# Transformer block with adaptive modulation, gated recurrence, differential attention and feed-forward

A Trainium2 kernel in Tile, and a series of changes to it. Each change is traced through the code, then its result is given.

The kernel computes one block for 512 tokens of width 1024: modulated normalisation, a gated linear recurrence beside differential attention, a gated output projection, and a squared-ReLU feed-forward part. Most weights stream by DMA through three slots of tag "w"; ScalarE and VectorE split the float32 operands of `mm3` into a high and a low part, and `mm3` adds three matmuls into a PSUM bank. Python generators interleave the head loop with the recurrence, projection and gate work listed in `PLAN`. The second feed-forward matrix is applied in four quarters, each with seven block products instead of eight, using sums of `w_ff2` blocks. Tiles come from tagged pools with fixed slot counts, and tracked reads and writes of each tile give the semaphore waits; the pool `mix` is closed before the feed-forward pool `ff` opens.

## The inputs

The reference program's inputs, by name, type and shape:

~~~text
x: float32 [1, 512, 1024]
c: float32 [1, 1024]
positions: int32 [1, 512]
w_ada: float32 [1, 1024, 6144]
b_ada: float32 [1, 6144]
w_in: float32 [1, 1024, 7168]
conv_w: float32 [1, 4, 1024]
conv_b: float32 [1, 1024]
rglru_wa: float32 [1, 8, 128, 128]
rglru_ba: float32 [1, 1024]
rglru_wx: float32 [1, 8, 128, 128]
rglru_bx: float32 [1, 1024]
rglru_lambda: float32 [1, 1024]
q_norm_gain: float32 [1, 64]
k_norm_gain: float32 [1, 64]
lambda_q1: float32 [1, 64]
lambda_k1: float32 [1, 64]
lambda_q2: float32 [1, 64]
lambda_k2: float32 [1, 64]
subln_gain: float32 [1, 128]
w_proj_rnn: float32 [1, 1024, 1024]
w_proj_attn: float32 [1, 1024, 1024]
w_out: float32 [1, 1024, 1024]
w_ff1: float32 [1, 1024, 4096]
w_ff2: float32 [1, 4096, 1024]
~~~

## The kernel

This version passes the check below. Parts that the changes do not touch are left out, as marked.

~~~python
import math
import numpy as np
import concourse.bass as bass
import concourse.tile as tile
from concourse import mybir
from concourse.masks import make_identity, make_causal_mask
F32 = mybir.dt.float32
F32R = mybir.dt.float32r
BF16 = mybir.dt.bfloat16
I32 = mybir.dt.int32
AF = mybir.ActivationFunctionType
ALU = mybir.AluOpType
AX = mybir.AxisListType
P = 128
S = 512
D = 1024
KC = D // P
TB = S // P
NH = 8
EPS = 1e-6
LAM_INIT = 0.8 - 0.6 * math.exp(-0.3 * 0)
PLAN = ("g0/s0 s1/g1 g2/g3 s2/s3/q1 s4 g4 t1/s5 g5/s6 q2 s7 v1 g6/t2 p0/g7/p1 p2/p3/q3 p4/p5/p6/t3/"
        "p7/m0/m1 m2/m3/m4/m5/m6 m7")
UNITS = [4.25, 5.25, 6.0, 6.75, 5.75, 5.25, 1.75, 5.5]
STEPS = 14
OUT_AT = 2
QT0 = 1
ADA = (2, 4)
HP = 130
TABLES = 4
DV0, DV1 = (0,), (0,)
NWARM, NWARM2 = 2, 1
RSQRT_MAGIC = 0x5F3759DF
V_CW, V_CB, V_BA, V_BX, V_LAM, V_BADA, V_SUB = 0, 32, 40, 48, 56, 64, 112
N_VEC = 113
def build(tc, out, x, xT_in, c, pos, vecs, reps, ada, w_xr, w_xr7, w_qk, w_v, w_gr, w_gm, w_lru,
# ... lines 37 to 39 left out
    with ExitStack() as es:
        const = es.enter_context(tc.tile_pool(name="const", bufs=1))
        wpool = es.enter_context(tc.tile_pool(name="w", bufs=3))
        big = es.enter_context(tc.tile_pool(name="big", bufs=1))
        tmp = es.enter_context(tc.tile_pool(name="tmp", bufs=1))
        psum = es.enter_context(tc.tile_pool(name="ps", bufs=1, space=bass.MemoryType.PSUM))
        mix_es = ExitStack()
        mix = mix_es.enter_context(tc.tile_pool(name="mix", bufs=1))
        B_Q, B_Y, B_M, B_H, B_V, B_T, B_A, B_R = 12, 24, 8, 16, 8, 4, 6, 5
        def slot(tag, bufs, name, dt=F32):
            return (big if tag in "mh" else mix).tile([P, S], dt, name=name, tag=tag, bufs=bufs)
        def t_(name, dt=F32, tag="t"):
            return (tmp if tag == "t" else mix).tile([P, S], dt, name=name, tag=tag,
                                                     bufs=dict(t=B_T, a=B_A, r=B_R)[tag])
        def tiny(name, n, dt=F32):
            return tmp.tile([P, n], dt, name=name, tag=f"s{n}", bufs=4 if n >= 32 else 12)
        def bank(name, tag="mm", bufs=4, dt=F32):
            return psum.tile([P, S], dt, name=name, tag=tag, bufs=bufs)
        def rsqrt(dst, src, n, mul, eps, name):
            eng = nc.vector
            v = tiny(name + "v", n)
            eng.tensor_scalar(v, src, mul, eps, op0=ALU.mult, op1=ALU.add)
            y = tiny(name + "y0", n, I32)
            eng.tensor_scalar(y, v.bitcast(I32), -0.5, float(RSQRT_MAGIC), op0=ALU.mult, op1=ALU.add)
            y = y.bitcast(F32)
            for it in range(3):
                a = tiny(f"{name}a{it}", n)
                eng.tensor_tensor(a, y, y, op=ALU.mult)
                b = tiny(f"{name}b{it}", n)
                y2 = dst if it == 2 else tiny(f"{name}y{it + 1}", n)
                eng.scalar_tensor_tensor(b, a, -0.5, v, op0=ALU.mult, op1=ALU.mult)
                eng.scalar_tensor_tensor(y2, b, 1.5, y, op0=ALU.add, op1=ALU.mult)
                y = y2
        def after(later, earlier):
            tc.add_manual_dep(later.ins, earlier.ins.name,
                              mybir.DependencyInfo(mybir.DependencyClass.NoSync, mybir.DependencyReason.DATA),
                              reason="activation tables")
        def f32(t):
            return t.bitcast(F32)
        n_unit = [0]
        last_wh = [None]
        def load_w(src, n=1024):
            u = n_unit[0]
            n_unit[0] += 1
            w = wpool.tile([P, 1024], F32, name=f"w{u}", tag="w", bufs=3)
            nc.sync.dma_start(w[:, :n], src)
            wh = wpool.tile([P, 1024], F32R, name=f"wh{u}", tag="wh", bufs=2)
            wl = wpool.tile([P, 1024], F32R, name=f"wl{u}", tag="wl", bufs=2)
            with tc.high_priority(HP):
                i_w = nc.scalar.copy(wh[:, :n], w[:, :n])
                nc.vector.tensor_tensor(wl[:, :n], w[:, :n], f32(wh)[:, :n], op=ALU.subtract)
            last_wh[0] = i_w
            return wh, wl
        def mm3(ps, lh, ll, rh, rl, first, last, more=False):
            nc.tensor.matmul(ps, lh, rh, start=first, stop=False, skip_group_check=more)
            nc.tensor.matmul(ps, lh, rl, start=False, stop=False, skip_group_check=more)
            nc.tensor.matmul(ps, ll, rh, start=False, stop=last, skip_group_check=more)
        def project(src, act, name):
            wh, wl = load_w(src)
            ps = bank(name)
            for k in range(KC):
                c0 = slice(k * P, (k + 1) * P)
                mm3(ps, wh[:, c0], wl[:, c0], act[k][0], act[k][1], k == 0, k == KC - 1)
            return ps
        def split_l(dst, src, h):
            return nc.vector.tensor_tensor(dst, src, f32(h), op=ALU.subtract)
# ... lines 106 to 112 left out
        vec = const.tile([P, N_VEC], F32, name="vec")
        nc.sync.dma_start(vec, vecs)
        ones = const.tile([P, P], F32, name="ones")
        nc.vector.memset(ones, 1.0)
        eps_t = const.tile([P, 1], F32, name="eps_t")
        nc.vector.memset(eps_t, EPS)
        ident = const.tile([P, P], F32, name="ident")
        make_identity(nc, ident)
        mask = const.tile([P, S], BF16, name="mask")
        nc.vector.memset(mask, 0.0)
        make_causal_mask(nc, mask[:, S - P:], 1e30)
        cb = const.tile([P, D], F32, name="cb")
# ... lines 125 to 130 left out
        bada = const.tile([P, 48], F32, name="bada")
# ... lines 132 to 135 left out
        mod = const.tile([P, 48], F32, name="mod")
        def ada_chunk(j, k):
            col = j * 8 + k
            w = wpool.tile([P, D], F32, name=f"ada{col}", tag="w", bufs=3)
            nc.sync.dma_start(w, ada[j, k])
            nc.vector.tensor_tensor_reduce(w, w, cb, 1.0, bada[:, col:col + 1], op0=ALU.mult,
                                           op1=ALU.add, accum_out=mod[:, col:col + 1])
        def ada_halves(j, k, prev=None):
            col = j * 8 + k
            start = bada[:, col:col + 1]
            for i in range(2):
                w = slot("q", B_Q, f"ada{col}_{i}")
                cols = slice(i * S, (i + 1) * S)
                nc.sync.dma_start(w, ada[j, k][:, cols])
                end = mod[:, col:col + 1] if i else tiny(f"adah{col}", 1)
                i_ = nc.vector.tensor_tensor_reduce(w, w, cb[:, cols], 1.0, start, op0=ALU.mult,
                                                    op1=ALU.add, accum_out=end)
                start = end
                if prev is not None:
                    after(i_, prev)
        def mcol(j, k):
            return mod[:, j * 8 + k:j * 8 + k + 1]
        ss = const.tile([P, TB], F32, name="ss")
        ssj = const.tile([P, TB, 2], F32, name="ssj")
# ... lines 160 to 167 left out
        def warm_pe(i, prev=None):
            m = nc.tensor.matmul(bank(f"warm{i}", "o", 1), ones, xt[TB - 1][1], start=True, stop=True)
            if prev is not None:
                after(m, prev)
# ... lines 172 to 174 left out
        rs = const.tile([P, TB], F32, name="rs")
# ... lines 176 to 182 left out
        def bcast_cols(src, name, *where):
            dg = t_(name + "d")
            nc.vector.tensor_tensor(dg.rearrange("p (a b) -> p a b", b=P),
                                    ident[:, None, :].to_broadcast([P, TB, P]),
                                    src[:, :, None].to_broadcast([P, TB, P]), op=ALU.mult)
            pb = bank(name, *where)
            nc.tensor.matmul(pb, ones, dg, start=True, stop=True)
            return pb
        def scale_x(j, cols, dve, p_act=None):
            last = None
            for i in range(TB):
                t = xt[i][j][:, cols]
                if i in dve:
                    last = nc.vector.tensor_scalar(t, t, rs[:, i:i + 1], None, op0=ALU.mult)
                else:
                    i_ = nc.scalar.activation(t, t, AF.Copy, scale=rs[:, i:i + 1])
                    if p_act is not None:
                        after(i_, p_act)
            return last
        first_dve = scale_x(0, slice(0, P), (0, 2))
        ada_halves(0, 0, first_dve)
        NK = 7
# ... lines 205 to 235 left out
        rep = mix.tile([P, 6, 64], F32, name="rep", tag="a", bufs=B_A)
        nc.sync.dma_start(rep, reps)
        pos_i = const.tile([P, TB], I32, name="pos_i")
# ... lines 239 to 246 left out
        def vtiny(name, n=8):
            return const.tile([P, n], F32, name=name)
# ... lines 249 to 269 left out
        lam2 = const.tile([P, 2], F32, name="lam2")
# ... lines 271 to 275 left out
        lame = const.tile([P, 2], F32, name="lame")
        nc.scalar.activation(lame, lam2, AF.Exp)
        nlam = const.tile([P, 1], F32, name="nlam")
        nc.vector.tensor_tensor(nlam, lame[:, 1:2], lame[:, 0:1], op=ALU.subtract)
        nc.vector.tensor_scalar(nlam, nlam, -LAM_INIT, None, op0=ALU.add)
        sg = const.tile([P, 1], F32, name="sg")
        i_ = nc.vector.tensor_scalar(sg, vec[:, V_SUB:V_SUB + 1], 1.0 - LAM_INIT, None, op0=ALU.mult)
        inv_freq = (np.float32(10000.0) ** (-np.arange(0, 64, 2, dtype=np.float32) / np.float32(64))).astype(np.float32)
        posf = const.tile([P, TB], F32, name="posf")
        after(nc.vector.tensor_copy(posf, pos_i), split0[TABLES])
        R = [P, TB, 32]
        def rtile(name):
            return mix.tile(R, F32, name=name, tag="a", bufs=B_A)
# ... lines 289 to 303 left out
        PI = 3.1415925
        nc.vector.tensor_scalar(ang, ang, PI, -PI, op0=ALU.min, op1=ALU.max)
        half_pi = const.tile([P, 1], F32, name="half_pi")
# ... lines 307 to 312 left out
        ct = const.tile([P, TB, 2, 64], F32, name="ct")
        st = const.tile([P, TB, 2, 64], F32, name="st")
# ... lines 315 to 326 left out
        def evac_xr(n, ps):
            t = slot("m", B_M, f"xrs{n}")
            nc.scalar.copy(t, ps)
            return t
        def lru_weights():
            wg = []
            for j in range(2):
                w = wpool.tile([P, 1024], F32, name=f"wg{j}", tag="w", bufs=3)
                nc.sync.dma_start(w, w_lru[j])
                halves = []
                for i in range(2):
                    wh = slot("v", B_V, f"wgh{j}_{i}", F32R)
                    wl = slot("v", B_V, f"wgl{j}_{i}", F32R)
                    nc.scalar.copy(wh, w[:, i * S:(i + 1) * S])
                    split_l(wl, w[:, i * S:(i + 1) * S], wh)
                    halves.append((wh, wl))
                wg.append(halves)
            return wg
        vcol = lambda base, n: vec[:, base + n:base + n + 1]
        def conv(n):
            cw = lambda j: vec[:, V_CW + n * 4 + j:V_CW + n * 4 + j + 1]
            xc = slot("y", B_Y, f"xc{n}")
            nc.scalar.activation(xc, xr[n], AF.Identity, bias=vcol(V_CB, n), scale=cw(3))
            for sft in (1, 2, 3):
                nc.vector.scalar_tensor_tensor(xc[:, sft:], xr[n][:, :S - sft], cw(3 - sft), xc[:, sft:],
                                               op0=ALU.mult, op1=ALU.add)
            return xc
        def gates(n, xc, prev):
            xh = t_(f"xch{n}", F32R)
            nc.scalar.copy(xh, xc)
            xl = t_(f"xcl{n}", F32R)
            split_l(xl, xc, xh)
            c0 = slice(n % 4 * P, (n % 4 + 1) * P)
            pg = [bank(f"pg{j}_{n}", "sc", 2) for j in range(2)]
            for j in range(2):
                mm3(pg[j], wg[j][n // 4][0][:, c0], wg[j][n // 4][1][:, c0], xh, xl, True, True)
            r = slot("y", B_Y, f"r{n}")
            after(nc.scalar.activation(r, pg[0], AF.Sigmoid, bias=vcol(V_BA, n)), prev)
            ig = t_(f"ig{n}", tag="a")
            after(nc.scalar.activation(ig, pg[1], AF.Sigmoid, bias=vcol(V_BX, n)), prev)
            nc.vector.tensor_tensor(xc, ig, xc, op=ALU.mult)
            th = slot("m", B_M, f"th{n}")
            last = nc.scalar.activation(th, r, AF.Tanh, scale=sp4[:, n:n + 1])
            return r, xc, th, last
        def lru_sqrt(n, u, th, prev):
            i = nc.scalar.activation(th, th, AF.Sqrt)
            after(i, prev)
            nc.vector.tensor_tensor(u, u, th, op=ALU.mult)
            return i
        def lru_scan(n, a, u, prev):
            after(nc.scalar.activation(a, a, AF.Exp, scale=sp8[:, n:n + 1]), prev)
            nc.vector.scalar_tensor_tensor(u, a, 1.0, u, op0=ALU.add, op1=ALU.mult)
            nc.vector.tensor_tensor_scan(u, a, u, 0.0, op0=ALU.mult, op1=ALU.add)
            return u
        def gelu_block(n):
            ps = project(w_gr[n], h, f"gr{n}")
            g = slot("y", B_Y, f"gel{n}")
            return g, nc.scalar.activation(g, ps, AF.Gelu_apprx_tanh)
        def y_rnn(n, hs, g):
            nc.vector.tensor_tensor(hs, hs, g, op=ALU.mult)
            yh = slot("y", B_Y, f"yh{n}", F32R)
            nc.scalar.copy(yh, hs)
            yl = slot("y", B_Y, f"yl{n}", F32R)
            split_l(yl, hs, yh)
            return yh, yl
        def run(gen):
            while True:
                try:
                    next(gen)
                except StopIteration as e:
                    return e.value
        def token_major(srcs, name):
            pss = [bank(f"{name}{t}") for t in range(TB)]
            for u in range(4):
                wh, wl = load_w(srcs[u])
                for t in range(TB):
                    tc0 = slice(t * P, (t + 1) * P)
                    for k2 in range(2):
                        k = 2 * u + k2
                        c0 = slice(k2 * S, (k2 + 1) * S)
                        mm3(pss[t], h[k][0][:, tc0], h[k][1][:, tc0], wh[:, c0], wl[:, c0],
                            k == 0, k == KC - 1)
                yield
            return pss
        def v_half(hf):
            pss = yield from token_major(w_v[hf], f"v{hf}_")
            vs = []
            for t in range(TB):
                v = slot("v", B_V, f"vs{hf}_{t}")
                nc.scalar.copy(v, pss[t])
                vs.append(v)
            return vs
        def qk_quarter(qt):
            pss = yield from token_major(w_qk[qt], f"qk{qt}_")
            s2 = tiny(f"qs{qt}", 32)
            rot = []
            v4 = lambda t: t.rearrange("p (m g d) -> p m g d", m=2, g=4)
            g8 = lambda t: t.rearrange("p (a b) -> p a b", b=64)
            for t in range(TB):
                raw = t_(f"raw{qt}_{t}", tag="r")
                nc.scalar.copy(raw, pss[t])
                rot.append(raw)
            for t in range(TB):
                raw = rot[t]
                sqt = t_(f"qsq{qt}_{t}", tag="r")
                nc.scalar.activation(sqt, raw, AF.Square)
                nc.vector.tensor_reduce(s2[:, t * 8:t * 8 + 8], g8(sqt), axis=AX.X, op=ALU.add)
                r4, s4 = v4(raw), v4(sqt)
                for hf in range(2):
                    a, b = slice(hf * 32, hf * 32 + 32), slice(32 - hf * 32, 64 - hf * 32)
                    nc.vector.tensor_tensor(s4[:, :, :, a], r4[:, :, :, b],
                                            st[:, t, :, None, a].to_broadcast([P, 2, 4, 32]), op=ALU.mult)
                nc.vector.tensor_tensor(r4, r4, ct[:, t, :, None, :].to_broadcast([P, 2, 4, 64]), op=ALU.mult)
                nc.vector.tensor_tensor(raw, raw, sqt, op=ALU.add)
            rq = tiny(f"rq{qt}", 32)
            rsqrt(rq, s2, 32, 1.0 / 64, EPS, f"rq{qt}")
            for t in range(TB):
                nc.vector.tensor_tensor(g8(rot[t]), g8(rot[t]),
                                        rq[:, t * 8:t * 8 + 8, None].to_broadcast([P, 8, 64]), op=ALU.mult)
            return rot
        def qk_transpose(qt, rot):
            res = []
            half = [slice(0, 64), slice(64, 128)]
            for j in (0, 2, 1, 3):
                pt = bank(f"qT{qt}_{j}", "tp", 1)
                for t in range(TB):
                    nc.tensor.transpose(pt[:, t * P:(t + 1) * P], rot[t][:, j * P:(j + 1) * P], ident)
                th = t_(f"qh{qt}_{j}", F32R)
                nc.scalar.copy(th, pt)
                tl = t_(f"ql{qt}_{j}", F32R)
                split_l(tl, pt, th)
                for m in range(2):
                    if j < 2:
                        st_ = slot("q", B_Q, f"qs{qt}_{j}_{m}", F32R)
                        nc.sync.dma_start(f32(st_)[half[0]], f32(th)[half[m]])
                        nc.sync.dma_start(f32(st_)[half[1]], f32(tl)[half[m]])
                        res.append(st_)
                    else:
                        pair = []
                        for x_, nm_ in ((th, "kh"), (tl, "kl")):
                            st_ = slot("q", B_Q, f"{nm_}{qt}_{j}_{m}", F32R)
                            nc.sync.dma_start(f32(st_)[half[0]], f32(x_)[half[m]])
                            nc.sync.dma_start(f32(st_)[half[1]], f32(x_)[half[m]])
                            pair.append(st_)
                        res.append(pair)
            return [((res[0], res[1]), (res[2], res[3])), ((res[4], res[5]), (res[6], res[7]))]
        def att(name, dt=F32):
            return t_(name, dt, "a")
        def softmax_step(hd, q, k, i, rr):
            n = (i + 1) * P
            nn = max(n, 256)
            qc = slice(i * P, (i + 1) * P)
            sums = tiny(f"sm{hd}_{i}", 2)
            es_ = []
            ps = [bank(f"sc{hd}_{i}_{m}", "sc", 2) for m in range(2)]
# ... lines 482 to 484 left out
            for m in range(2):
# ... lines 486 to 489 left out
                nc.scalar.activation(e[:, :n], e[:, :n], AF.Exp, bias=nm, scale=-1.0,
                                     accum_out=sums[:, m:m + 1])
                es_.append(e)
            rc = rr[:, 2 * i:2 * i + 2]
            nc.vector.reciprocal(rc, sums)
            cc = tiny(f"cc{hd}_{i}", 1)
            nc.vector.scalar_tensor_tensor(cc, sums[:, 0:1], nlam, rc[:, 1:2], op0=ALU.mult, op1=ALU.mult)
            nc.vector.scalar_tensor_tensor(es_[0][:, :n], es_[1][:, :n], cc, es_[0][:, :n],
                                           op0=ALU.mult, op1=ALU.add)
            return es_[0]
        def weights_t(hd, a, i):
            n = (i + 1) * P
            pt = bank(f"aT{hd}_{i}", "tp", 1)
            for j in range(i + 1):
                nc.tensor.transpose(pt[:, j * P:(j + 1) * P], a[:, j * P:(j + 1) * P], ident)
            aT = att(f"aTs{hd}_{i}")
            if i % 2:
                nc.scalar.copy(aT[:, :n], pt[:, :n])
            else:
                nc.vector.tensor_copy(aT[:, :n], pt[:, :n])
            return aT
        def value_step(aT, i, v, vc, po):
            n = (i + 1) * P
            for j in range(i + 1):
                nc.tensor.matmul(po[:, i * P:n], aT[:, j * P:(j + 1) * P], v[j][:, vc * P:(vc + 1) * P],
                                 start=(j == 0), stop=(j == i))
        def head_norm(hd, po, rr):
            o1 = t_(f"o1{hd}")
            os_ = tiny(f"os{hd}", 4)
            nc.scalar.copy(o1, po)
            osq = t_(f"osq{hd}")
            for t in range(TB):
                nc.scalar.activation(osq[:, t * P:(t + 1) * P], o1[:, t * P:(t + 1) * P], AF.Square,
# ... lines 523 to 533 left out
        def head_out(hd, o1):
            pt = bank(f"yT{hd}", "tp", 1)
            for t in range(TB):
                nc.tensor.transpose(pt[:, t * P:(t + 1) * P], o1[:, t * P:(t + 1) * P], ident)
            yh = slot("y", B_Y, f"yah{hd}", F32R)
            nc.scalar.activation(yh, pt, AF.Copy, scale=sg)
            yl = slot("y", B_Y, f"yal{hd}", F32R)
            nc.vector.scalar_tensor_tensor(yl, pt, sg, f32(yh), op0=ALU.mult, op1=ALU.subtract)
            return yh, yl
        xr = [evac_xr(n, xr_ps[n]) for n in range(NK)]
        xr.append(evac_xr(NK, project(w_xr7, h, "xr7")))
        wg = lru_weights()
        qk0 = run(qk_quarter(0))
        gel, xcs = [], []
        for n in range(KC):
            gel.append(gelu_block(n))
            xcs.append(conv(n))
        lg = []
        gv = v_half(0)
        for n in range(KC):
            if n % 2 == 0:
                next(gv)
            lg.append(gates(n, xcs[n], gel[-1][1]))
            if n == QT0:
                qk0 = qk_transpose(0, qk0)
        v0 = run(gv)
        sqs = [lru_sqrt(n, lg[n][1], lg[n][2], lg[-1][3]) for n in range(KC)]
        y_att = [None] * NH
        th0, m0, th1 = [], [], []
        qks, vs = {0: qk0}, {0: v0}
        yr = []
        def gate(n, th):
            ps = project(w_gm[n], h, f"gm{n}")
            nc.scalar.activation(th, ps, AF.Tanh, scale=0.5)
            return th
        def gate0(n):
            th0.append(gate(n, slot("m", B_M, f"m0_{n}")))
        def proj_rnn(n):
            pp = project(w_pr[n], yr, f"pr{n}")
            nc.vector.scalar_tensor_tensor(th0[n], th0[n], 1.0, pp, op0=ALU.add, op1=ALU.mult)
            m0.append(th0[n])
        def fill():
            rot = {}
            for group in PLAN.split("/"):
                for op in group.split():
                    o, n = op[0], int(op[1:])
                    if o == "g":
                        gate0(n)
                    elif o == "s":
                        hs = lru_scan(n, lg[n][0], lg[n][1], sqs[-1])
                        yr.append(y_rnn(n, hs, gel[n][0]))
                    elif o == "q":
                        rot[n] = yield from qk_quarter(n)
                    elif o == "t":
                        qks[n] = qk_transpose(n, rot.pop(n))
                    elif o == "v":
                        vs[n] = yield from v_half(n)
                    elif o == "p":
                        proj_rnn(n)
                        ada_chunk(ADA[0], n)
                    elif o == "m":
                        th1.append(gate(KC + n, slot("y", B_Y, f"thg{KC + n}")))
                        ada_chunk(ADA[1], n)
                if o not in "qv":
                    yield
        def heads():
            todo, out_ = [], None
            for hd in range(NH):
                while hd // 2 not in qks or hd // 4 not in vs:
                    yield "need"
                q, k = qks[hd // 2][hd % 2]
                rr = tiny(f"rr{hd}", 8)
                po = None
                for i in range(TB):
                    a = softmax_step(hd, q, k, i, rr)
                    yield hd
                    if i == 0:
                        po = bank(f"po{hd}", "o", 1)
                    if i == OUT_AT and out_ is not None:
                        y_att[hd - 1] = head_out(hd - 1, out_)
                    for d in todo:
                        d()
                        yield hd
                    aT = []
                    todo = [lambda hd=hd, a=a, i=i, aT=aT: aT.append(weights_t(hd, a, i)),
                            lambda i=i, aT=aT, hd=hd, po=po: value_step(aT[0], i, vs[hd // 4], hd % 4, po)]
                for d in todo:
                    d()
                    yield hd
                todo = []
                out_ = head_norm(hd, po, rr)
                yield hd
            y_att[NH - 1] = head_out(NH - 1, out_)
        fl = fill()
        cost = 0.0
        for hd in heads():
            if hd == "need":
                next(fl, None)
                continue
            cost += UNITS[hd] / STEPS
            while cost > 0:
                next(fl, None)
                cost -= 1.0
        for _ in fl:
            pass
        mg = []
        for n in range(KC):
            pp = project(w_pa[n], y_att, f"pa{n}")
            ada_chunk(3, n)
            th = t_(f"mg{n}")
            nc.vector.scalar_tensor_tensor(th, th1[n], 1.0, pp, op0=ALU.add, op1=ALU.mult)
            nc.vector.tensor_tensor(th, th, m0[n], op=ALU.add)
            mh = slot("y", B_Y, f"mh{n}", F32R)
            nc.scalar.copy(mh, th)
            ml = slot("q", B_Q, f"ml{n}", F32R)
            split_l(ml, th, mh)
            mg.append((mh, ml))
        g1h = const.tile([P, 8], F32, name="g1h")
        nc.vector.tensor_scalar(g1h, mod[:, 16:24], 0.5, None, op0=ALU.mult)
        x1, hu = [], []
        acc = t_("acc", tag="a")
        for n in range(KC):
            po = project(w_out[n], mg, f"wo{n}")
            xo = t_(f"xo{n}", tag="r")
            nc.sync.dma_start(xo, xT_in[n])
            t = slot("m", B_M, f"x1_{n}")
            nc.vector.scalar_tensor_tensor(t, po, g1h[:, n:n + 1], xo, op0=ALU.mult, op1=ALU.add)
            x1.append(t)
            if n == 0:
                nc.scalar.activation(acc, t, AF.Square)
            else:
                s = t_(f"sq1_{n}")
                nc.scalar.activation(s, t, AF.Square)
                nc.vector.tensor_tensor(acc, acc, s, op=ALU.add)
            uh = slot("y", B_Y, f"huh{n}", F32R)
            nc.scalar.activation(uh, t, AF.Copy, scale=mcol(4, n))
            ul = slot("y", B_Y, f"hul{n}", F32R)
            nc.vector.scalar_tensor_tensor(ul, t, mcol(4, n), f32(uh), op0=ALU.mult, op1=ALU.subtract)
            hu.append((uh, ul))
        shf = const.tile([P, 8, 2], F32R, name="shf")
        nc.vector.tensor_copy(shf[:, :, 0:1], mod[:, 24:32, None])
        nc.vector.tensor_tensor(shf[:, :, 1:2], mod[:, 24:32, None], f32(shf)[:, :, 0:1], op=ALU.subtract)
        pss = bank("ss2", "tp", 1)
        for t in range(TB):
            nc.tensor.matmul(pss[:, 2 * t:2 * t + 2], acc[:, t * P:(t + 1) * P], ones[:, 0:2], start=True, stop=True)
        rs2 = tiny("rs2", 4)
        rsqrt(rs2, pss[:, 0:2 * TB:2], 4, 1.0 / D, EPS, "r2")
        rb2p = bcast_cols(rs2, "rb2", "sc", 2)
        rb2 = t_("rb2s")
        nc.scalar.copy(rb2, rb2p)
        NU = 2
        early = []
        pcs = bank("shift2w", "o", 1)
        for n in range(NU):
            wh, wl = load_w(w_ff1[0, n])
            ps = bank(f"f1e{n}")
            for k in range(KC):
                c0 = slice(k * P, (k + 1) * P)
                mm3(ps, wh[:, c0], wl[:, c0], hu[k][0], hu[k][1], k == 0, k == KC - 1)
            for k in range(KC):
                c0 = slice(k * P, (k + 1) * P)
                nc.tensor.matmul(pcs[:, 2 * n:2 * n + 2], wh[:, c0], shf[:, k], start=k == 0, stop=False)
                nc.tensor.matmul(pcs[:, 2 * n:2 * n + 2], wl[:, c0], shf[:, k], start=False, stop=k == KC - 1)
            early.append(ps)
        shw = const.tile([P, NU], F32, name="shw")
        nc.vector.tensor_reduce(shw, pcs[:, :2 * NU].rearrange("p (a b) -> p a b", b=2), axis=AX.X, op=ALU.add)
        h2 = []
        for k in range(KC):
            t = t_(f"h2f{k}")
            nc.vector.scalar_tensor_tensor(t, x1[k], mcol(4, k), rb2p, op0=ALU.mult, op1=ALU.mult)
            hh = slot("h", B_H, f"h2h{k}", F32R)
            nc.scalar.activation(hh, t, AF.Identity, bias=mcol(3, k))
            hl = slot("h", B_H, f"h2l{k}", F32R)
            nc.vector.scalar_tensor_tensor(hl, t, mcol(3, k), f32(hh), op0=ALU.add, op1=ALU.subtract)
            h2.append((hh, hl))
        mix_es.close()
        ff = es.enter_context(tc.tile_pool(name="ff", bufs=1))
        C = [[[ff.tile([P, S], F32, name=f"C{r}{c}{t}", tag="c", bufs=8) for t in range(2)]
              for c in range(2)] for r in range(2)]
        H2 = S // 2
        def hidden_relu(qd, n, dst):
            if qd == 0 and n < NU:
                nc.vector.tensor_tensor(dst, early[n], rb2, op=ALU.mult)
                nc.scalar.activation(dst, dst, AF.Relu, bias=shw[:, n:n + 1])
            else:
                ps = project(w_ff1[qd, n], h2, f"f1_{qd}_{n}")
                nc.scalar.activation(dst, ps, AF.Relu)
        def hidden(qd, ahead):
            raw = [ff.tile([P, 4, S], F32, name=f"r2_{qd}_{c}", tag="raw", bufs=2) for c in range(2)]
            for n in range(KC):
                rl = raw[n // 4][:, n % 4, :]
                if n < len(ahead):
                    nc.scalar.activation(rl, ahead[n], AF.Square)
                else:
                    hidden_relu(qd, n, rl)
                    nc.scalar.activation(rl, rl, AF.Square)
            return raw
        def out_product(qd, raw, beside):
            A = [[raw[k][:, :, r * H2:(r + 1) * H2] for k in range(2)] for r in range(2)]
            B = {}
            def get_b(k, c):
                if (k, c) not in B:
                    B[k, c] = []
                    for hf in range(2):
                        b = ff.tile([P, 4, 2 * P], F32, name=f"b{qd}_{k}{c}{hf}", tag="b", bufs=8)
                        k0 = (4 * k + 2 * hf) * P
                        nc.sync.dma_start(b, w_ff2[qd, 4 * c:4 * c + 4, :, k0:k0 + 2 * P].rearrange("n p f -> p n f"))
                        B[k, c].append(b)
                return B[k, c]
            def split_a(src, name, parts=1):
                ah = ff.tile([P, 4, H2], F32R, name=f"{name}h{qd}", tag="ah", bufs=3)
                al = ff.tile([P, 4, H2], F32R, name=f"{name}l{qd}", tag="al", bufs=3)
                for i in range(parts):
                    q = slice(i * 4 // parts, (i + 1) * 4 // parts)
                    nc.scalar.copy(ah[:, q], src[:, q])
                    split_l(al[:, q], src[:, q], ah[:, q])
                return ah, al
            def split_b(b, name, odd):
                v = b.rearrange("p n (k f) -> p k n f", f=P)
                if odd:
                    wh = wpool.tile([P, 1024], F32R, name=f"{name}h", tag="wh", bufs=2)
                    wl = wpool.tile([P, 1024], F32R, name=f"{name}l", tag="wl", bufs=2)
                else:
                    wh = ff.tile([P, 1024], F32R, name=f"{name}h", tag="bh", bufs=2)
                    wl = ff.tile([P, 1024], F32R, name=f"{name}l", tag="bl", bufs=2)
# ... lines 759 to 765 left out
            def add_c(r, c, ps, sign):
                for t in range(2):
                    dst = C[r][c][t]
                    if qd == 0 and (r, c, t) not in seen:
                        seen.add((r, c, t))
                        nc.scalar.activation(dst, ps[t], AF.Copy, scale=float(sign))
                    else:
                        nc.vector.tensor_tensor(dst, dst, ps[t], op=ALU.add if sign > 0 else ALU.subtract)
            def product(name, a, bs, ps, first):
                fs = [split_b(b, f"{name}_{qd}_{i}", i) for i, b in enumerate(bs)]
                for hf in range(2):
                    for t in range(2):
                        for kk in range(2):
                            k = 2 * hf + kk
                            ts = slice(t * P, (t + 1) * P)
                            mm3(ps[t], a[0][:, k, ts], a[1][:, k, ts], fs[hf][0][:, kk], fs[hf][1][:, kk],
                                first and k == 0, k == 3, not first)
            def last_product(a, bs):
                fs = [split_b(b, f"pl_{i}", i) for i, b in enumerate(bs)]
                for n in range(4):
                    ps = bank(f"pl{n}")[:, :H2]
                    fc = slice(n * P, (n + 1) * P)
                    for k in range(4):
                        wh, wl = (w[:, k % 2, fc] for w in fs[k // 2])
                        mm3(ps, wh, wl, a[0][:, k], a[1][:, k], k == 0, k == 3)
                    cols = slice(H2, S)
                    nc.vector.scalar_tensor_tensor(x1[n][:, cols], ps, mcol(5, n), x1[n][:, cols],
                                                   op0=ALU.mult, op1=ALU.add)
                    nc.sync.dma_start(out[n][:, cols], x1[n][:, cols])
            def sums(dsts, srcs):
                with tc.high_priority(HP):
                    for d, s_ in zip(dsts, srcs):
                        nc.vector.tensor_tensor(d, d, s_, op=ALU.add)
            X = [bank(f"X{qd}_{t}", "sc", 2) for t in range(2)]
            b11 = get_b(0, 0)
            product("p1", split_a(A[0][0], "a11", 2), b11, X, True)
            sx = ff.tile([P, 4, H2], F32, name=f"sx{qd}", tag="sx", bufs=1)
            with tc.high_priority(HP):
                for i in range(2):
                    q = slice(2 * i, 2 * i + 2)
                    nc.vector.tensor_tensor(sx[:, q], A[1][0][:, q], A[1][1][:, q], op=ALU.subtract)
                s1 = split_a(sx, "s1", 2)
            add_c(0, 0, X, 1)
            def second():
                a12 = split_a(A[0][1], "a12", 2)
                Y = [bank(f"Y{qd}_{t}") for t in range(2)]
                product("p2", a12, get_b(1, 0), Y, True)
                add_c(0, 0, Y, 1)
            if qd == 3:
                second()
            b12 = get_b(0, 1)
            sums(b11, b12)
            Z = [bank(f"Z{qd}_{t}") for t in range(2)]
            product("p5", s1, b11, Z, True)
            beside()
            with tc.high_priority(HP):
                nc.vector.tensor_tensor(sx, sx, A[0][0], op=ALU.subtract)
                s2 = split_a(sx, "s2")
            add_c(1, 1, Z, 1)
            b22 = get_b(1, 1)
            sums(b11, b22)
            product("p6", s2, b11, X, False)
            beside()
            with tc.high_priority(HP):
                nc.vector.tensor_tensor(sx, sx, A[0][1], op=ALU.add)
                s4 = split_a(sx, "s4")
            add_c(0, 1, X, -1)
            product("p3", s4, b22, Z, False)
            nc.vector.tensor_tensor(A[0][0], A[0][0], A[1][0], op=ALU.subtract)
            s3 = split_a(A[0][0], "s3")
            add_c(0, 1, Z, 1)
            sums(b12, b22)
            product("p7", s3, b12, X, False)
            add_c(1, 1, X, -1)
            if qd < 3:
                second()
            a22 = split_a(A[1][1], "a22")
            sums(b11, get_b(1, 0))
            if qd < 3:
                product("p4", a22, b11, X, False)
                add_c(1, 0, X, 1)
                return
            add_c(1, 0, X, 1)
            for n in range(4):
                finish(n, 0, 2)
            for n in range(4):
                finish(n, 2, 4, False)
            for n in range(4, KC):
                finish(n, 0, 4)
            last_product(a22, b11)
        n_fin = [0]
        def finish(n, t0, t1, store=True):
            pt = bank(f"cT{n}_{t0}", *(("tp", 1), ("o", 1))[n_fin[0] % 2])
            n_fin[0] += 1
            for t in range(t0, t1):
                nc.tensor.transpose(pt[:, t * P:(t + 1) * P], C[t // 2][n // 4][t % 2][:, n % 4 * P:(n % 4 + 1) * P],
                                    ident)
            cols = slice(t0 * P, t1 * P)
            nc.vector.scalar_tensor_tensor(x1[n][:, cols], pt[:, cols], mcol(5, n), x1[n][:, cols],
                                           op0=ALU.mult, op1=ALU.add)
            if store:
                nc.sync.dma_start(out[n][:, cols], x1[n][:, cols])
        ahead = []
        for qd in range(4):
            raw = hidden(qd, ahead)
            if qd == 0:
                for n in range(KC):
                    ada_chunk(5, n)
            ahead = []
            def beside():
                if qd < 3:
                    ahead.append(t_(f"ahead{qd + 1}_{len(ahead)}"))
                    hidden_relu(qd + 1, len(ahead) - 1, ahead[-1])
            beside()
            out_product(qd, raw, beside)
def layout(inputs):
    f = {k: np.asarray(v) for k, v in inputs.items()}
    con = np.ascontiguousarray
    def blocks(w):
        kk, nn = w.shape
        return con(w.reshape(kk // P, P, nn // P, P).transpose(2, 1, 0, 3)).reshape(nn // P, P, kk)
    def rows2(w):
        return con(w.reshape(4, 2, P, S).transpose(0, 2, 1, 3)).reshape(4, P, 2 * S)
# ... lines 889 to 892 left out
    vecs = np.concatenate([
        f["conv_w"][0].reshape(4, KC, P).transpose(2, 1, 0).reshape(P, 32),
        feat(f["conv_b"][0]), feat(f["rglru_ba"][0]), feat(f["rglru_bx"][0]), feat(f["rglru_lambda"][0]),
        feat(f["b_ada"][0]), f["subln_gain"][0][:, None]], axis=1)
    reps = np.stack([f[n][0] for n in ("q_norm_gain", "k_norm_gain", "lambda_q1", "lambda_k1",
                                       "lambda_q2", "lambda_k2")])
    lru = lambda w: w[0].transpose(1, 0, 2).reshape(P, D)
    ff2 = f["w_ff2"][0]
    return {
        "x": con(f["x"].reshape(TB, P, D)),
        "xT_in": con(f["x"][0].T).reshape(KC, P, S),
        "c": con(f["c"]),
        "pos": con(f["positions"].reshape(TB, P).T),
        "vecs": con(vecs),
        "reps": con(np.broadcast_to(reps, (P, 6, 64))),
        "ada": con(f["w_ada"][0].T).reshape(6, KC, P, D),
        "w_xr": con(xr[:, :7 * P]).reshape(KC, P, 7 * P),
        "w_xr7": blocks(xr[:, 7 * P:])[0],
        "w_qk": np.stack([rows2(np.concatenate([q[:, t * 256:t * 256 + 256], k[:, t * 256:t * 256 + 256]], axis=1))
# ... lines 912 to 918 left out
        "w_out": blocks(f["w_out"][0]),
        "w_ff1": blocks(f["w_ff1"][0]).reshape(4, KC, P, D),
        "w_ff2": np.stack([blocks(ff2[t * D:(t + 1) * D]) for t in range(4)]),
    }
def kernel(**inputs):
    import concourse.bacc as bacc
    from concourse.bass_utils import run_bass_kernel_spmd
    nc = bacc.Bacc("TRN2", target_bir_lowering=False, num_devices=1)
    arrays, args = {}, {}
    for name, a in layout(inputs).items():
        arrays[f"in_{name}"] = a
        args[name] = nc.dram_tensor(f"in_{name}", a.shape, mybir.dt.from_np(a.dtype), kind="ExternalInput").ap()
    out = nc.dram_tensor("out_dram", (KC, P, S), F32, kind="ExternalOutput").ap()
# ... lines 932 to 937 left out
~~~

## The check

Each version is built for the chip and then run in the instruction-level simulator with its race detector on. The run must end, and the outputs must be finite and agree with the reference within bounds. A version can fail by a data race (a PSUM bank conflict among them), a semaphore race, a deadlock, NaN or inf, wrong values, a read of memory that it has not written, or a refusal by the build. The simulator fills memory that was never written with NaN and refuses most reads of bytes that still belong to an earlier tile. Tile gives a tile its slot at its first write; tiles of one tag take their slots in the order in which the code first writes them, while other ready work may be reordered; a deadlock over slots is found when the kernel is built.

## Change 1, to the kernel above

This one passes the check and is taken as given; a later change starts from it.

~~~diff
--- before.py
+++ after.py
@@ -731,15 +731,32 @@
         def out_product(qd, raw, beside):
             A = [[raw[k][:, :, r * H2:(r + 1) * H2] for k in range(2)] for r in range(2)]
             B = {}
+            def src_b(k, c, hf):
+                k0 = (4 * k + 2 * hf) * P
+                return w_ff2[qd, 4 * c:4 * c + 4, :, k0:k0 + 2 * P].rearrange("n p f -> p n f")
+            def load_b(name, *parts):
+                res = []
+                for hf in range(2):
+                    b = ff.tile([P, 4, 2 * P], F32, name=f"b{qd}_{name}{hf}", tag="b", bufs=8)
+                    nc.sync.dma_start(b, src_b(*parts[0], hf))
+                    for p_ in parts[1:]:
+                        nc.gpsimd.dma_start(b, src_b(*p_, hf), accum_op=ALU.add)
+                    res.append(b)
+                return res
             def get_b(k, c):
                 if (k, c) not in B:
-                    B[k, c] = []
-                    for hf in range(2):
-                        b = ff.tile([P, 4, 2 * P], F32, name=f"b{qd}_{k}{c}{hf}", tag="b", bufs=8)
-                        k0 = (4 * k + 2 * hf) * P
-                        nc.sync.dma_start(b, w_ff2[qd, 4 * c:4 * c + 4, :, k0:k0 + 2 * P].rearrange("n p f -> p n f"))
-                        B[k, c].append(b)
+                    B[k, c] = load_b(f"{k}{c}", (k, c))
                 return B[k, c]
+            by_dma = qd == 3
+            def b_sum(name, acc, k, c, *parts):
+                if not by_dma:
+                    sums(acc, get_b(k, c))
+                    return acc
+                if acc is None:
+                    return load_b(name, *parts, (k, c))
+                for hf, b in enumerate(acc):
+                    nc.gpsimd.dma_start(b, src_b(k, c, hf), accum_op=ALU.add)
+                return acc
             def split_a(src, name, parts=1):
                 ah = ff.tile([P, 4, H2], F32R, name=f"{name}h{qd}", tag="ah", bufs=3)
                 al = ff.tile([P, 4, H2], F32R, name=f"{name}l{qd}", tag="al", bufs=3)
~~~

## Change 2, to the kernel above

~~~diff
--- before.py
+++ after.py
@@ -543,11 +543,18 @@
         xr = [evac_xr(n, xr_ps[n]) for n in range(NK)]
         xr.append(evac_xr(NK, project(w_xr7, h, "xr7")))
         wg = lru_weights()
-        qk0 = run(qk_quarter(0))
+        qk0 = qk_quarter(0)
+        for n in range(4):
+            next(qk0)
+            for i in range(2):
+                ada_halves(ADA[0], 2 * n + i)
+        qk0 = run(qk0)
         gel, xcs = [], []
         for n in range(KC):
             gel.append(gelu_block(n))
             xcs.append(conv(n))
+            if n >= 4:
+                ada_halves(ADA[1], n - 4)
         lg = []
         gv = v_half(0)
         for n in range(KC):
~~~

The change steps `qk_quarter(0)` by hand and issues `ada_halves` for all of `ADA[0]` and four columns of `ADA[1]` early, while the `ada_chunk` calls in `fill` remain. Two things are to be checked: whether `mod` columns computed twice hold the same values at every read, and whether the half tiles release their slots of tag "q" before `qk_transpose` needs them.

`ADA` is `(2, 4)`. The hand-stepped loop gives `2 * n + i` = 0 to 7, columns 16 to 23 of `mod`; `n - 4` gives columns 32 to 35. Each call sums 512 products from `bada`, then 512 more from that partial result. `PLAN` still holds `p0` to `p7` and `m0` to `m7`, so `ada_chunk` rewrites columns 16 to 23 and 32 to 39 with the same sum taken over 1024 products. The readers, `g1h` and `mcol(4, n)`, stand after `for _ in fl:`. The tracked write-after-write and read-after-write put them behind `ada_chunk`, so each read sees its value.

Twelve calls write 24 half tiles through the 12 slots of tag "q". A half is filled by its DMA and last used by its own `tensor_tensor_reduce`, which needs `cb` and `start`, both from earlier code; the partial results have 12 slots of tag "s1". Four `next(qk0)` calls match the `yield` in `for u in range(4):`, and `run` fetches the returned `rot`. So all 12 slots come back for the 12 tiles of `qk_transpose`.

Verdict: it passes the check.

Result: the version passed the check.

## Change 3, on top of change 1

~~~diff
--- before.py
+++ after.py
@@ -727,6 +727,8 @@
                 else:
                     hidden_relu(qd, n, rl)
                     nc.scalar.activation(rl, rl, AF.Square)
+                if qd in (1, 2) and n >= 4:
+                    ada_chunk(5, 4 * (qd - 1) + n - 4)
             return raw
         def out_product(qd, raw, beside):
             A = [[raw[k][:, :, r * H2:(r + 1) * H2] for k in range(2)] for r in range(2)]
@@ -830,36 +832,34 @@
                 add_c(0, 0, Y, 1)
             if qd == 3:
                 second()
-            b12 = get_b(0, 1)
-            sums(b11, b12)
+            t1 = b_sum("t1", None if by_dma else b11, 0, 1, (0, 0))
             Z = [bank(f"Z{qd}_{t}") for t in range(2)]
-            product("p5", s1, b11, Z, True)
+            product("p5", s1, t1, Z, True)
             beside()
             with tc.high_priority(HP):
                 nc.vector.tensor_tensor(sx, sx, A[0][0], op=ALU.subtract)
                 s2 = split_a(sx, "s2")
             add_c(1, 1, Z, 1)
-            b22 = get_b(1, 1)
-            sums(b11, b22)
-            product("p6", s2, b11, X, False)
+            t2 = b_sum("t2", None if by_dma else t1, 1, 1, (0, 0), (0, 1))
+            product("p6", s2, t2, X, False)
             beside()
             with tc.high_priority(HP):
                 nc.vector.tensor_tensor(sx, sx, A[0][1], op=ALU.add)
                 s4 = split_a(sx, "s4")
             add_c(0, 1, X, -1)
-            product("p3", s4, b22, Z, False)
+            product("p3", s4, get_b(1, 1), Z, False)
             nc.vector.tensor_tensor(A[0][0], A[0][0], A[1][0], op=ALU.subtract)
             s3 = split_a(A[0][0], "s3")
             add_c(0, 1, Z, 1)
-            sums(b12, b22)
-            product("p7", s3, b12, X, False)
+            t3 = b_sum("t3", None if by_dma else get_b(0, 1), 1, 1, (0, 1))
+            product("p7", s3, t3, X, False)
             add_c(1, 1, X, -1)
             if qd < 3:
                 second()
             a22 = split_a(A[1][1], "a22")
-            sums(b11, get_b(1, 0))
+            t4 = b_sum("t4", t2, 1, 0)
             if qd < 3:
-                product("p4", a22, b11, X, False)
+                product("p4", a22, t4, X, False)
                 add_c(1, 0, X, 1)
                 return
             add_c(1, 0, X, 1)
@@ -869,7 +869,7 @@
                 finish(n, 2, 4, False)
             for n in range(4, KC):
                 finish(n, 0, 4)
-            last_product(a22, b11)
+            last_product(a22, t4)
         n_fin = [0]
         def finish(n, t0, t1, store=True):
             pt = bank(f"cT{n}_{t0}", *(("tp", 1), ("o", 1))[n_fin[0] % 2])
@@ -885,9 +885,6 @@
         ahead = []
         for qd in range(4):
             raw = hidden(qd, ahead)
-            if qd == 0:
-                for n in range(KC):
-                    ada_chunk(5, n)
             ahead = []
             def beside():
                 if qd < 3:
~~~

The change forms the last quarter's `w_ff2` block sums by accumulating DMAs through `b_sum`, and moves the `ada_chunk(5, ...)` calls into `hidden` for quarters 1 and 2. Two things are to be checked: whether `t1` to `t4` hold the required sums, with slots of tag "b" and ordered accumulations, and whether all eight columns are written before `finish` and `last_product` read them.

For `qd` 0 to 2, `b_sum` runs `sums(acc, get_b(k, c))` on the same tiles: `b11` gains blocks (0,1), (1,1) and (1,0), and block (0,1) gains (1,1). In quarter 3, `load_b` builds `t1` = (0,0)+(0,1), `t2` = (0,0)+(0,1)+(1,1) and `t3` = (0,1)+(1,1); `t4` adds (1,0) into `t2` after `p6` has read it. The Trainium skill's DMA page puts accumulation on GpSimd and asks for a wait on the earlier DMA's semaphore; each accumulate writes a tile that the DMA before it wrote, so the tracked dependence supplies that wait. Block (0,0), block (1,0), `t1` and `t2` fill the eight slots of tag "b". Block (1,1) and `t3` need four more, and (0,0) ends with `p1`, (1,0) with `p2`, so both pairs return from earlier code.

`4 * (qd - 1) + n - 4` with `n` 4 to 7 gives 0 to 3 in quarter 1 and 4 to 7 in quarter 2: columns 40 to 47. `finish` and `last_product` stand behind the `return` under `if qd < 3:`, hence in quarter 3, after both.

Verdict: it passes the check.

Result: the version passed the check.

## Change 4, on top of change 3

~~~diff
--- before.py
+++ after.py
@@ -451,9 +451,10 @@
                 pt = bank(f"qT{qt}_{j}", "tp", 1)
                 for t in range(TB):
                     nc.tensor.transpose(pt[:, t * P:(t + 1) * P], rot[t][:, j * P:(j + 1) * P], ident)
-                th = t_(f"qh{qt}_{j}", F32R)
+                tag = "t" if qt else "a"
+                th = t_(f"qh{qt}_{j}", F32R, tag)
                 nc.scalar.copy(th, pt)
-                tl = t_(f"ql{qt}_{j}", F32R)
+                tl = t_(f"ql{qt}_{j}", F32R, tag)
                 split_l(tl, pt, th)
                 for m in range(2):
                     if j < 2:
@@ -543,17 +544,27 @@
         xr = [evac_xr(n, xr_ps[n]) for n in range(NK)]
         xr.append(evac_xr(NK, project(w_xr7, h, "xr7")))
         wg = lru_weights()
-        qk0 = run(qk_quarter(0))
+        qk0 = qk_quarter(0)
+        for n in range(4):
+            next(qk0)
+            for i in range(2):
+                ada_halves(ADA[0], 2 * n + i)
+        qk0 = run(qk0)
         gel, xcs = [], []
         for n in range(KC):
             gel.append(gelu_block(n))
             xcs.append(conv(n))
+            if n >= 4:
+                ada_halves(ADA[1], n - 4)
         lg = []
         gv = v_half(0)
         for n in range(KC):
             if n % 2 == 0:
                 next(gv)
             lg.append(gates(n, xcs[n], gel[-1][1]))
+            if n == 0:
+                for i in range(4, KC):
+                    ada_halves(ADA[1], i)
             if n == QT0:
                 qk0 = qk_transpose(0, qk0)
         v0 = run(gv)
@@ -590,10 +601,8 @@
                         vs[n] = yield from v_half(n)
                     elif o == "p":
                         proj_rnn(n)
-                        ada_chunk(ADA[0], n)
                     elif o == "m":
                         th1.append(gate(KC + n, slot("y", B_Y, f"thg{KC + n}")))
-                        ada_chunk(ADA[1], n)
                 if o not in "qv":
                     yield
         def heads():
~~~

The change computes all `ADA` columns early with `ada_halves`, drops their `ada_chunk` calls from `fill`, and puts the `th` and `tl` of `qk_transpose(0, ...)` under tag "a". Two things are to be checked: whether each `mod` column of both `ADA` groups is written before its readers, and whether tags "a" and "q" supply slots in code order without a circular wait.

`ada_halves(ADA[0], 2 * n + i)` covers `k` = 0 to 7, columns 16 to 23. For `ADA[1]`, `n - 4` covers `k` = 0 to 3 and `range(4, KC)` covers 4 to 7, columns 32 to 39. The second half of each call writes `mod[:, col:col + 1]`. The readers are `mod[:, 16:24]` in `g1h` and `mcol(4, n)` in the `w_out` and `h2` loops, all later in the code and ordered behind these writes by the tracked dependence on `mod`.

Sixteen calls pass 32 half tiles through the 12 slots of tag "q". Each is released by its own reduce, which reads `cb` and `start` and no later tile, so the slots return for the 2 + 4 + 2 + 4 = 12 tiles of `qk_transpose(0, qk0)`. In tag "a" the order is `ig0`, `ig1`, eight `th` and `tl` tiles, `ig2`. `ig` ends with the multiply into `xc`; `th` and `tl` end with their DMAs into "q". Those need `pt`, `rot` and "q" slots, all supplied by earlier code, so the waits for six slots point backwards.

Verdict: it passes the check.

Result: the version passed the check.

## Change 5, to the kernel above

~~~diff
--- before.py
+++ after.py
@@ -451,9 +451,10 @@
                 pt = bank(f"qT{qt}_{j}", "tp", 1)
                 for t in range(TB):
                     nc.tensor.transpose(pt[:, t * P:(t + 1) * P], rot[t][:, j * P:(j + 1) * P], ident)
-                th = t_(f"qh{qt}_{j}", F32R)
+                tag = "t" if qt else "a"
+                th = t_(f"qh{qt}_{j}", F32R, tag)
                 nc.scalar.copy(th, pt)
-                tl = t_(f"ql{qt}_{j}", F32R)
+                tl = t_(f"ql{qt}_{j}", F32R, tag)
                 split_l(tl, pt, th)
                 for m in range(2):
                     if j < 2:
~~~

The change allocates the `th` and `tl` tiles of `qk_transpose` under tag "a" for quarter 0 and leaves them under tag "t" for the others. Two things are to be checked: whether the eight tiles pass through the six slots of tag "a" between `ig` and the `att` tiles without a circular wait, and whether their DMAs into tag "q" finish before each slot's reuse.

`qk_transpose(0, qk0)` is called after `gates` for `n` = 0 and 1, so around this call the tiles of tag "a" are first written in the order `ig0`, `ig1`, then `th` and `tl` for `j` = 0, 2, 1, 3, then `ig2`, and much later the `att` tiles. `ig` is released by `nc.vector.tensor_tensor(xc, ig, xc, op=ALU.mult)`. `th` needs the bank `pt`, `tl` needs `pt` and `th`, and `pt` needs `rot`; all precede it in code. The seventh and eighth tiles, for `j` = 3, wait for two of six slots whose holders need nothing of `j` = 3, and `ig2` waits behind them without feeding them.

For `j` < 2 each of `th` and `tl` is read by two DMAs, for the other two by four. Their targets are 2 + 4 + 2 + 4 = 12 tiles for the 12 slots of tag "q", so no target waits for another of this call. The Trainium skill's DMA page counts a DMA as landed at its full increment; the tracked release of `th` and `tl` waits for that, so a slot's next writer follows the copies.

Verdict: it passes the check.

Result: the version passed the check.

## Change 6, to the kernel above

~~~diff
--- before.py
+++ after.py
@@ -868,9 +868,6 @@
         ahead = []
         for qd in range(4):
             raw = hidden(qd, ahead)
-            if qd == 0:
-                for n in range(KC):
-                    ada_chunk(5, n)
             ahead = []
             def beside():
                 if qd < 3:
~~~

The change removes the loop that calls `ada_chunk(5, n)` for every `n` after `hidden` in quarter 0. Two things are to be checked: whether columns 40 to 47 of `mod` are written before `finish` and `last_product` read them through `mcol(5, n)`, and whether the remaining tiles of tag "w" in `wpool` still get their slots in code order.

`mcol(5, n)` is `mod[:, j * 8 + k:j * 8 + k + 1]` with `j` = 5, so columns 40 to 47. The deleted loop ran `ada_chunk(5, n)` for `n` 0 to 7, and `accum_out=mod[:, col:col + 1]` filled those eight. The `ada_chunk` calls that stay fill others: `ADA[0]` 16 to 23, `ada_chunk(3, n)` 24 to 31, `ADA[1]` 32 to 39. Quarters 0 to 2 leave `out_product` at `return`. Quarter 3 goes on to `finish(0, 0, 2)`, whose `scalar_tensor_tensor` takes `mcol(5, n)`, column 40, as its scalar operand. The tile `mod` has its place in `const`, but these bytes have lost their writer, and the first such read meets memory never written. A chip would scale the feed-forward result by whatever bytes lay there, so the output would be wrong too.

Tag "w" loses eight tiles between the loads of quarter 0 and the first `beside()`. Each remaining load waits for a slot whose holder is last read by earlier code, so three slots still serve in order and the build completes. The read of `mod` stops the run.

Verdict: it reads memory that it has not written, or goes out of bounds.

Result: the version read memory that it had not written, or went out of bounds.

~~~text
RuntimeError: Attempt to read data for sbuf tensor mod_123 (id: 24) accessed memory that's uninitialized
~~~
